# A change to a kernel

A Trainium2 kernel in raw Bass. Each change is traced through the code before it is run; then its result is given, and at the end why.

## The inputs

From the reference program:

~~~python
D_MODEL = 1024
BATCH = 1
SEQ = 512
DEPTH = 1
CHUNK = 64
D_MIX = D_MODEL
D_MLSTM = D_MIX // 2
N_MLSTM_HEADS = 4
DH_MLSTM = D_MLSTM // N_MLSTM_HEADS
CONV_W = 4
D_GMLP = D_MIX - D_MLSTM
N_GMLP_GROUPS = 8
DG_GMLP = D_GMLP // N_GMLP_GROUPS
GMLP_BLOCK = 128
D_IN = 4 * D_MLSTM + 2 * N_MLSTM_HEADS + 2 * D_GMLP
N_EXPERT_GROUPS = 4
EXPERTS_PER_GROUP = 8
N_EXPERTS = N_EXPERT_GROUPS * EXPERTS_PER_GROUP
TOP_K = 2
D_FF_EXPERT = 512
MOE_BLOCK = 128
EPS = 1e-6
DEPTH_2 = 2
N_MIXERS = 2
N_HGRN_LAYERS = (DEPTH_2 + 1) // 2
N_ATTN_LAYERS = DEPTH_2 // 2
HGRN_EXPAND = 128
HGRN_HEADS = D_MODEL // HGRN_EXPAND
HGRN_KEY_DIM = HGRN_EXPAND
HGRN_VAL_DIM = D_MODEL // HGRN_HEADS
HGRN_QK_WIDTH = HGRN_HEADS * HGRN_KEY_DIM
HGRN_V_WIDTH = HGRN_HEADS * HGRN_VAL_DIM
HGRN_IN_WIDTH = 2 * HGRN_QK_WIDTH + 2 * HGRN_V_WIDTH
HGRN_CHUNK = 64
ATTN_HEAD_DIM = 128
DILATED_GROUPS = ((128, 1), (512, 4), (2048, 16))
HEADS_PER_GROUP = 4
N_GROUPS = len(DILATED_GROUPS)
def setup_inputs(seed=0):
    out = dict(first_inputs(seed))
    for name, value in second_inputs(seed + 1).items():
        if name != "x":
            out[name + "_2"] = value
    return out
def setup_inputs(seed=0):
    import zlib
    import numpy as np
    out = dict(_drawn_inputs(seed))
    spreads = {}
    factors = {'b_igate': 64.0,
     'g_gmlp_v': 128.384,
     'b_spatial': 200.0,
     'b_router_group': 3.001,
     'b_router_expert': 3.042,
     'norm_mix_2': 3.174,
     'norm_ffn_2': 3.084,
     'hgrn_lb_logits_2': 2.816,
     'hgrn_out_norm_2': 4.092,
     'final_norm_2': 7.119}
    for name, (base, spread) in spreads.items():
        noise = np.random.default_rng([zlib.crc32(name.encode()), seed]).standard_normal(out[name].shape)
        drawn = base * np.exp(spread * noise) if base else spread * noise
        out[name] = __import__('jax').numpy.asarray(drawn.astype(out[name].dtype))
    for name, factor in factors.items():
        out[name] = (out[name] * factor).astype(out[name].dtype)
    return out
~~~

## The kernel

This version passes the check below. Parts that the changes do not touch are left out, as marked.

~~~python
from contextlib import ExitStack
import numpy as np
import concourse.bass as bass
from concourse import mybir
ALU = mybir.AluOpType
ACT = mybir.ActivationFunctionType
AX = mybir.AxisListType
F32 = mybir.dt.float32
F32R = mybir.dt.float32r
I32 = mybir.dt.int32
U32 = mybir.dt.uint32
P = 128
# ... lines 13 to 17 left out
H1 = 4
HALF = D // 2
NG = 8
NE = 32
# ... lines 22 to 52 left out
NPAIR = NE // 2
SHARED = NPAIR // 2
EXTRA = SHARED + 1
GROUPS = NPAIR + 1
# ... lines 57 to 69 left out
C_COLS, C_N = columns(("ident", P), ("ones", P), ("upper", P), ("strict", P), ("iota128", P), ("negmask", P),
                      ("sel", H1 * P), ("eps", 1), ("iota32", NE), ("lane", NE), ("limit", NE))
# ... lines 72 to 96 left out
def build(nc, x_in, weights_in, constants_in, phase1_in, phase2_in, phase3_in, out):
    with ExitStack() as ctx:
# ... lines 99 to 109 left out
        at_x = at_b + 28 * T * 4
        arena_end = at_x + 608
        ctx.enter_context(nc.sbuf_tensor("arena", [P, arena_end - arena_at], mybir.dt.uint8))
        def place(name, shape, at, dt=F32):
            return nc.alloc_sbuf_tensor_at(name, [P] + shape, dt, offset=at)
# ... lines 115 to 125 left out
        eps = cols(con, C_COLS, "eps")
# ... lines 127 to 152 left out
        small = place("small", [16, TB], at_a2 + 6 * KB2 + 64)
        y_tmp = place("y_tmp", [T], at_a2 + 7 * KB2)
        par2 = place("par2", [P2_N], at_par)
        xn = place("xn", [TB, D], at_b)
        x_rows = place("x_rows", [2, D], at_b + 8 * KB2)
        xe = place("xe", [KC, P], at_b + 12 * KB2)
        xe_extra = place("xe_extra", [KC, P], at_b)
        gate_extra, hid_extra = place("gate_extra", [FE], at_b + 2 * KB2), place("hid_extra", [FE], at_b + 3 * KB2)
        gate = place("gate", [FE], at_b + 16 * KB2)
        hid = place("hid", [FE], at_b + 17 * KB2)
        hid_t = place("hid_t", [4, P], at_b + 18 * KB2)
        y_rows = place("y_rows", [2, D], at_b + 20 * KB2)
        moe_w = [place(f"moe_w{s}", [UNIT], (at_raw if s < 8 else at_a - 8 * UNIT * 4) + s * UNIT * 4)
                 for s in range(PAIR_UNITS)]
        wr_hi = place("wr_hi", [KC, 36], at_b + 24 * KB2, F32R)
        wr_lo = place("wr_lo", [KC, 36], at_b + 24 * KB2 + 1152, F32R)
        logit_t = place("logit_t", [T], at_b + 16 * KB2)
        at_r = [at_a2]
        def over_scale(v):
            return over_slots[0:CAP, bass.ds(v, 1), 2:3].rearrange("p v c -> p (v c)").bitcast(F32)
        def overflowing(eng):
            eng.wait_ge(dest_ready, 1)
            return eng.value_load(over_int[0:1, N_OVER:N_OVER + 1]) > 0
        def tiny(name, shape, dt=F32):
            t = place(name, shape, at_r[0], dt)
            at_r[0] += -(-int(np.prod(shape)) * 4 // 32) * 32
            assert at_r[0] <= at_b
            return t
        rms2 = tiny("rms2", [8, TB])
        logit, gap = tiny("logit", [TB, 36]), tiny("gap", [TB, EG])
        in_group, chosen = tiny("in_group", [TB, EG]), tiny("chosen", [TB, EG, PER])
        le1, le2 = tiny("le1", [TB, PER]), tiny("le2", [TB, PER])
        first, second = tiny("first", [TB, PER]), tiny("second", [TB, PER])
        best = tiny("best", [8, TB])
        weight = tiny("weight", [2, TB])
        owns = tiny("owns", [2, TB, NE])
        both, row, lift = tiny("both", [TB, NE]), tiny("row", [TB, NE]), tiny("lift", [TB, NE])
        over = tiny("over", [TB, NE])
        n_over, over_end, over_start = tiny("n_over", [NE]), tiny("over_end", [NE]), tiny("over_start", [NE])
        is_first = tiny("is_first", [TB, NE])
        over_cmp, over_e = tiny("over_cmp", [N_OVER, NE]), tiny("over_e", [N_OVER])
        over_int = tiny("over_int", [N_OVER + 1], I32)
        before_all = tiny("before_all", [TB, NE])
        dest_f, dest = tiny("dest_f", [2, TB]), tiny("dest", [2, TB], I32)
        pairs = tiny("pairs", [TB, 2, 4], I32)
        slots = tiny("slots", [2, NPAIR], I32)
        slot_scale = tiny("slot_scale", [NPAIR])
        extra_slots = tiny("extra_slots", [4], I32)
        over_slots = tiny("over_slots", [N_OVER, 4], I32)
        seat_of, scale_hi = tiny("seat_of", [2, TB, 4]), tiny("scale_hi", [TB], F32R)
        in_pair = tiny("in_pair", [2 * TB, NPAIR])
        fullest, order_f = tiny("fullest", [NPAIR]), tiny("order_f", [NPAIR])
        is_shared, shared_experts = tiny("is_shared", [NPAIR]), tiny("shared_experts", [NE])
        order_int = tiny("order_int", [NPAIR], I32)
        by_pair_seat, by_round_seat, moved = [tiny(name, [4, NPAIR]) for name in ("by_pair_seat", "by_round_seat", "moved")]
# ... lines 208 to 213 stand in the diff
        square_out = [place(f"square_out{n}", [T], at_b + (22 + n) * KB2) for n in range(2)]
        y_pairs = [place(f"y_pairs{b}", [2, D], at_b + 20 * KB2 if b == 3 else at_a + 4 * b * KB2) for b in range(TB)]
        OVER_ROWS = (2 + N_OVER) * CAP
        token_rows = nc.dram_tensor("token_rows", [T, D], F32, kind="Internal").ap()
        pair_rows = nc.dram_tensor("pair_rows", [2 * T, D], F32, kind="Internal").ap()
        slot_table = nc.dram_tensor("slot_table", [OVER_ROWS, 4], I32, kind="Internal").ap()
        hs = place("hs", [KC, T], at_res)
        over_weights = place("over_weights", [4, UNIT], at_a)
        TABLE = OVER_ROWS * 4
        no_pairs = place("no_pairs", [48], at_x, I32)
        y_mark = place("y_mark", [8], at_x + 320, I32)
        par3 = place("par3", [P3_N], at_par)
        sq = [place(f"sq{n}", [T], at_b + (24 + n) * KB2) for n in range(2)]
        sq_acc = place("sq_acc", [T], at_b + 26 * KB2)
        rms = place("rms", [T], at_a2 + 2 * KB2)
        row_sum = place("row_sum", [TB, D], at_b)
        row_sq = [place(f"row_sq{b}", [D], at_b + at * KB2) for b, at in enumerate((8, 10, 16, 18))]
        late = place("late", [8, TB], at_x + 192)
        late_diag = [place(f"late_diag{n}", [TB, P], at_b + at * KB2) for n, at in enumerate((12, 24))]
        late_row = [place(f"late_row{n}", [T], at_b + at * KB2) for n, at in enumerate((14, 13))]
        share_diag = place("share_diag", [2, TB, P], at_b + 26 * KB2)
        o_hi = place("o_hi", [HH, T], at_b, F32R)
        o_lo = place("o_lo", [HH, T], at_b + 8 * KB2, F32R)
        fx = place("fx", [2, T], at_b + 16 * KB2)
        at_room = at_par
        assert P3_FIRST == 6 * T
        key = [place("key0", [2, T], at_b + 18 * KB2), place("key1", [2, T], at_con + C_COLS["upper"][0] * 4)]
        run = [place(f"run{n}", [2, T], at) for n, at in enumerate((at_b + 20 * KB2, at_room))]
        qry = [place(f"qry{n}", [2, T], at) for n, at in enumerate((at_b + 22 * KB2, at_room + 2 * KB2))]
        val = [place(f"val{n}", [TB, 256], at) for n, at in enumerate((at_b + 26 * KB2, at_room + 4 * KB2))]
        far_q = place("far_q", [T], at_b + 24 * KB2)
        far_k = place("far_k", [T], at_b + 25 * KB2)
        o_raw = place("o_raw", [HH, T], at_b)
        o_tmp = place("o_tmp", [HH, T], at_b + 8 * KB2)
        reset = place("reset", [T], at_b + 15 * KB2)
        ws = place("ws", [TB, T], at_a2)
        k_dec = [place(f"k_dec{n}", [T], at_a2 + (4 + 2 * n) * KB2) for n in range(2)]
        q_dec = [place(f"q_dec{n}", [T], at_a2 + (5 + 2 * n) * KB2) for n in range(2)]
        b_exp = place("b_exp", [2], at_x + 352)
        turn = place("turn", [8], at_x + 576)
        lbs = [place(f"lbs{n}", [KC], at_x + 384 + 32 * n) for n in range(6)]
        mix_gain = lbs[5]
        hid2_hi = place("hid2_hi", [FA, T], at_b, F32R)
        hid2_lo = place("hid2_lo", [FA, T], at_b + FA * KB2, F32R)
        f_gate = [place(f"f_gate{n}", [T], at_a2 + (4 + n) * KB2) for n in range(2)]
        f_hid = [place(f"f_hid{n}", [T], at_a2 + (6 + n) * KB2) for n in range(2)]
        prob = place("prob", [8192], at_b)
        vals = place("vals", [3, TB, AH * P], at_b + 16 * KB2)
        q_rot = [place(f"q_rot{n}", [T], at_a2 + n * KB2) for n in range(2)]
        k_rot = [place(f"k_rot{n}", [T], at_a2 + (2 + n) * KB2) for n in range(2)]
        r_cos = [place(f"r_cos{n}", [T], at_a2 + (4 + n) * KB2) for n in range(2)]
        r_sin = [place(f"r_sin{n}", [T], at_a2 + (6 + n) * KB2) for n in range(2)]
        ao_at = [(at_a2 + h * KB2, at_a2 + (AH + h) * KB2) for h in range(AH)]
        ao_at += [(at_b + (8 + 2 * h) * KB2, at_b + (9 + 2 * h) * KB2) for h in range(AH)]
        ao_at += [(at_b + 2 * h * KB2, at_b + (2 * h + 1) * KB2) for h in range(AH)]
        ao_hi = [place(f"ao_hi{i}", [T], at, F32R) for i, (at, _) in enumerate(ao_at)]
        ao_lo = [place(f"ao_lo{i}", [T], at, F32R) for i, (_, at) in enumerate(ao_at)]
        at_stat = at_par + P3_COLS["levels"][0] * 4
        at_stat += -at_stat % 32
        stat = [place(f"stat{g}", [TB, 8], at_stat + 128 * g) for g in range(3)]
        stat_turned = place("stat_turned", [TB, 8], at_stat + 384)
        share = place("share", [3, TB, AH], at_stat + 768)
        share_turned = place("share_turned", [TB, AH], at_stat + 960)
        top = place("top", [TB, AH], at_stat + 1152)
        den = place("den", [TB, AH], at_stat + 1216)
        r_col = place("r_col", [TB], at_stat + 1280)
        out_tile = [place(f"out_tile{b}", [D], at_a + 2 * b * KB2) for b in range(TB)]
        out_sq = [place(f"out_sq{n}", [T], at_a + (8 + n) * KB2) for n in range(TB)]
        out_rms = place("out_rms", [8, TB], at_a + 12 * KB2)
# ... lines 283 to 333 left out
        AFTER_MOE = 16 * NPAIR
# ... lines 335 to 366 left out
        rows_set = sem("rows_set")
        x_gathered = [sem("x_gathered0"), sem("x_gathered1")]
        y_free = [sem("y_free0"), sem("y_free1")]
# ... lines 370 to 375 left out
        STORED_FROM, LANDED_FROM = 16 * (NPAIR // 2 + 1), 16 * (NPAIR // 2)
# ... lines 377 to 380 left out
        pairs_stored, PAIRS_STORED = rows_set, 3
        hs_out, HS_OUT = logits_copied, TB
        diag_ready, DIAG_READY = owns_ready, 1
        late_ready, LATE_READY = narrow_hi, 2
        pre_ready, PRE_READY = xn_ready, 2 * TB
        n_acc, row_done = sem("n_acc"), sem("row_done")
        h_added = sem("h_added")
        lb_arg, lb_exp = sem("lb_arg"), sem("lb_exp")
        proj_ready, f_sig, f_ready, f_log, run_ready = (sem("proj_ready"), sem("f_sig"), sem("f_ready"), sem("f_log"),
                                                        sem("run_ready"))
        q_taken, v_taken, g_taken = sem("q_taken"), sem("v_taken"), sem("g_taken")
        set_up, gap_to_ref, lev_exp, k_ready, q_ready = (sem("set_up"), sem("gap_to_ref"), sem("lev_exp"),
                                                         sem("k_ready"), sem("q_ready"))
        lev_ready, lev_taken = sem("lev_ready"), sem("lev_taken")
        far_exp, far_kq, far_ready, far_taken = sem("far_exp"), sem("far_kq"), sem("far_ready"), sem("far_taken")
        o_sum, o_sq, o_gated, o_ss, o_root, o_ready, o_hi_ready, o_lo_ready = [
            sem(n) for n in ("o_sum", "o_sq", "o_gated", "o_ss", "o_root", "o_ready", "o_hi_ready", "o_lo_ready")]
        f_scaled, f_gated, F_GATED_FROM = sem("f_scaled"), set_up, 5
        r_ready, r_turned, r_col_ready = soft_arg, g_turned, wsp_ready
        f_silu, f_prod, f_hi, f_lo = sem("f_silu"), sem("f_prod"), sem("f_hi"), sem("f_lo")
        v_ready, rope_mul, rope_ready, sc_ready, sc_max, sc_gap, sc_exp, sc_sum = [
            sem(n) for n in ("v_ready", "rope_mul", "rope_ready", "sc_ready", "sc_max", "sc_gap", "sc_exp", "sc_sum")]
        share_arg, share_exp, share_ready = sem("share_arg"), sem("share_exp"), sem("share_ready")
        p_ready, p_turned, pt_ready, ao_sum, ao_hi_ready, ao_lo_ready = [
            sem(n) for n in ("p_ready", "p_turned", "pt_ready", "ao_sum", "ao_hi_ready", "ao_lo_ready")]
        fin_root, fin_ready = sem("fin_root"), sem("fin_ready")
        block = ctx.enter_context(nc.Block())
        STREAM_END = N_UNITS
        @block.sync
        def _(sp):
            sp.dma_start(res[:], x_in.rearrange("(b p) d -> p b d", p=P)).then_inc(x_landed, 16)
            sp.dma_start(con[:], constants_in).then_inc(con_landed, 16)
            sp.dma_start(par1[:], phase1_in).then_inc(con_landed, 16)
            for n in range(RAW):
                sp.dma_start(raw[:, n], weights_in[n]).then_inc(raw_landed[n], 16)
            for n in range(RAW, U_MOE):
                sp.wait_ge(lo_ready, n + 1 - RAW)
                sp.dma_start(raw[:, n % RAW], weights_in[n]).then_inc(raw_landed[n % RAW], 16)
            for j in range(PER_EXPERT):
                for b in range(2):
                    s = 2 * j + b
                    if s < RAW:
                        sp.wait_ge(lo_ready, U_MOE - RAW + s + 1)
                    elif s == RAW:
                        sp.wait_ge(unit_used, U_MOE)
                    elif s == 8:
                        sp.wait_ge(logits_ready, TB)
                    sp.dma_start(moe_w[s][:], weights_in[U_MOE + PER_EXPERT * b + j]).then_inc(raw_landed[s], 16)
            sp.wait_ge(order_ready, ORDER_READY + 1)
            with sp.Fori(1, NPAIR) as i:
                first_unit = sp.value_load(order_int[0:1, bass.ds(i, 1)]) * PAIR_UNITS + U_MOE
                for j in range(PER_EXPERT):
                    for b in range(2):
                        s = 2 * j + b
                        sp.wait_ge(unit_used, i * PAIR_UNITS + (U_MOE + s + 1 - PAIR_UNITS))
                        sp.dma_start(moe_w[s][:], weights_in[bass.ds(first_unit + (PER_EXPERT * b + j), 1)]
                                     .rearrange("u p n -> p (u n)")).then_inc(raw_landed[s], 16)
            for j in range(RAW):
# ... lines 439 to 444 stand in the diff
            def stream(first, end):
                with sp.Fori(first, end) as i:
                    for j in range(RAW):
                        sp.wait_ge(lo_ready, i * RAW + (nth(U_HG) + j + 1 - RAW))
                        sp.dma_start(raw[:, j], weights_in[bass.ds(i * RAW + (U_EXTRA + j), 1)].rearrange("u p n -> p (u n)")) \
                            .then_inc(raw_landed[j], 16)
            turns = (U_QKV + 18 - U_HG) // RAW
            stream(1, turns)
            for j in range(RAW):
                n = turns * RAW + j
                sp.wait_ge(lo_ready, nth(U_HG) + n + 1 - RAW)
                sp.dma_start(raw[:, j], weights_in[U_EXTRA + n]).then_inc(raw_landed[j], 16)
                g = 1 + j // 2
                if j % 2 == 0:
                    sp.wait_ge(v_ready, 4 * g)
                    sp.dma_start(v_rows[g - 1].rearrange("(b p) d -> p b d", p=P), vals[:, g]).then_inc(v_stored, 16)
                else:
                    sp.wait_ge(v_stored, AFTER_MOE + 16 * g)
                    sp.dma_start(vals[:, g], v_rows[g - 1].rearrange("(p b) d -> p b d", b=TB)).then_inc(v_back, 16)
            stream(turns + 1, (N_UNITS - U_HG) // RAW)
            for b in range(TB):
                sp.wait_ge(fin_ready, b + 1)
                sp.dma_start(out[b * P:(b + 1) * P, :], out_tile[b][:]).then_inc(out_stored[b % 2], 16)
            for n in range(2):
                sp.wait_ge(out_stored[n], AFTER_MOE + 32)
        @block.tensor
        def _(pe):
            def unit_wait(n):
                pe.wait_ge(hi_ready, nth(n) + 1)
                pe.wait_ge(lo_ready, nth(n) + 1)
            def product(out_ap, a_hi, a_lo, b_hi, b_lo, first, last):
                nc.tensor.matmul(out_ap, a_hi, b_hi, start=first, stop=False)
                nc.tensor.matmul(out_ap, a_hi, b_lo, start=False, stop=False)
                return nc.tensor.matmul(out_ap, a_lo, b_hi, start=False, stop=last)
            def feature_chunk(out_ap, s, m, after=None, halfway=None):
                for k in range(KC):
                    if halfway is not None and k == 4:
                        halfway()
                    if after is not None:
                        if after and k == 4:
                            norm(after)
                        normed(after, k)
                    w = slice(k * 256 + m * P, k * 256 + m * P + P)
                    mm = product(out_ap, w_hi[:, s, w], w_lo[:, s, w], u_hi[:, k], u_lo[:, k], k == 0, k == KC - 1)
                return mm
            def token_chunk(out_ap, s, tokens):
                for k in range(KC):
                    w = slice(k * 256, k * 256 + 256)
                    mm = product(out_ap, u_hi[:, k, tokens], u_lo[:, k, tokens], w_hi[:, s, w], w_lo[:, s, w],
                                 k == 0, k == KC - 1)
                return mm
            pe.wait_ge(con_landed, 32)
            pe.wait_ge(xs_ready, TB)
            for c in range(KC):
                if c >= 4:
                    pe.wait_ge(u_lo_ready, c - 3)
# ... lines 501 to 676 left out
            for n in range(2 * TB):
                if n % TB == 0:
                    pe.wait_ge(seats_ready, SEATS_READY + n // TB + 1)
                mm = nc.tensor.matmul(bank[7][:, 0:4 * NPAIR], at_seat[:, n], of_pair[:, n].rearrange("p c g -> p (c g)"),
# ... lines 681 to 782 left out
            expert_round(GROUPS - 1, NPAIR - 1, None)
# ... lines 784 to 1080 left out
                for n, (b, s) in enumerate(tiles):
                    mm = nc.tensor.transpose(bank[at + n // 4][:, n % 4 * P:n % 4 * P + P], pr[:, b, s * P:s * P + P], ident)
                mm.then_inc(p_turned, 1)
            def weigh_values(i):
                g, h = HEADS[i] // AH, HEADS[i] % AH
                pr, tiles = probability_tiles(HEADS[i])
                pe.wait_ge(pt_ready, i + 1)
                if g:
                    pe.wait_ge(v_back, AFTER_MOE + 16 * g)
                else:
                    pe.wait_ge(v_ready, 10 + 2 * (h // 2))
                if i >= 2:
                    pe.wait_ge(ao_lo_ready, i - 1)
                flat = pr.rearrange("p b s -> p (b s)")
                for n, (b, s) in enumerate(tiles):
                    from_block = b - 1 + s if g == 0 and b else b
                    mm = nc.tensor.matmul(bank[6 + i % 2][:, b * P:b * P + P], vals[:, g, from_block, h * P:h * P + P],
                                          flat[:, n * P:n * P + P], start=s == 0, stop=s == 1 or not (g == 0 and b))
                mm.then_inc(ao_sum, 1)
            for vu in range(6):
                n = U_QKV + 12 + vu
                unit_wait(n)
                if vu < 2:
                    pe.wait_ge(rope_mul, 22 + 2 * vu)
                else:
                    pe.wait_ge(v_ready, 2 * vu - 2)
                for b in range(TB):
                    to = bank[2 * (vu % 2) + b // 2]
                    for k in range(KC):
                        w = slice(k * 256, k * 256 + 256)
                        mm = product(to[:, b % 2 * 256:b % 2 * 256 + 256], tokens_of(u_hi, k, b),
                                     tokens_of(u_lo, k, b), w_hi[:, n % 2, w], w_lo[:, n % 2, w], k == 0, k == KC - 1)
                    if b == TB - 1:
                        mm.then_inc(unit_used, 1)
                    s = TB * vu + b
                    if s == 1:
                        attention_scores(5)
                    for i in weigh_at(s):
                        weigh_values(i)
                    for i in turn_at(s):
                        turn_probabilities(i)
            weigh_values(3 * AH - 2)
            weigh_values(3 * AH - 1)
            def head_ready(c):
                pe.wait_ge(ao_hi_ready, c + 1)
                pe.wait_ge(ao_lo_ready, c + 1)
            out_rows(U_AO, 3 * AH, lambda c: (ao_hi[c][:], ao_lo[c][:]), head_ready)
            ffn(1, U_FF1)
        @block.scalar
        def _(act):
            steps = Count(act_step)
            def chain(instruction):
                act.wait_ge(act_step, steps.mark(instruction))
            def split(n):
                act.wait_ge(raw_landed[n % RAW], (AFTER_MOE if n >= U_HG else 0) + 16 * (nth(n) // RAW + 1))
# ... lines 1136 to 1141 stand in the diff
                    act.wait_ge(sq_ready, b)
                nc.scalar.activation(junk[:], res[:, b], ACT.Square, accum_out=small[:, 0, b:b + 1]).then_inc(sq_ready, 1)
            act.wait_ge(rms_arg, 1)
            nc.scalar.activation(small[:, 2], small[:, 1], ACT.Sqrt).then_inc(root_ready, 1)
            act.wait_ge(con_landed, 32)
            nc.scalar.activation(wif_hi[:], cols(par1, P1_COLS, "w_if").rearrange("p (k c) -> p k c", k=KC), ACT.Copy) \
                .then_inc(narrow_hi, 1)
            split(0)
            for c in range(KC):
                act.wait_ge(turned, c + 1)
                nc.scalar.activation(u_hi[:, c], bank[c % 4][:], ACT.Copy,
                                     scale=cols(par1, P1_COLS, "n1g")[:, c:c + 1]).then_inc(u_hi_ready, 1)
            for n in range(N_IN):
                split(n + 1)
                for half in range(2):
                    q = 2 * n + half
                    ready = (in_ready, n + 1) if half == 0 else (unit_used, n + 1)
                    if q < 8:
                        act.wait_ge(in_conv, q + 1)
                        nc.scalar.activation(qk[:, q], qk[:, q], ACT.Silu).then_inc(qk_ready, 1)
                        continue
                    act.wait_ge(*ready)
                    if n in (4, 5):
                        dst = vg[:, 2 * half:2 * half + 2, (n - 4) * 256:(n - 4) * 256 + 256]
                        src, f = bank[q % 4][:].rearrange("p (b c) -> p b c", b=2), ACT.Gelu_apprx_tanh
                    elif n in (6, 7):
                        dst = ug[:, 2 * half:2 * half + 2, (n - 6) * 256:(n - 6) * 256 + 256]
                        src, f = bank[q % 4][:].rearrange("p (b c) -> p b c", b=2), ACT.Gelu_apprx_tanh
                    elif n in (8, 9):
                        dst = so[:, 2 * half:2 * half + 2, (n - 8) * 256:(n - 8) * 256 + 256]
                        src, f = bank[q % 4][:].rearrange("p (b c) -> p b c", b=2), ACT.Sigmoid
                    else:
                        h = 2 * (n - 10)
                        dst = vm[:, 2 * half:2 * half + 2, h * VH:(h + 2) * VH].rearrange("p b (h c) -> p b h c", c=VH)[:, :, :, 0:P]
                        src, f = bank[q % 4][:].rearrange("p (b h c) -> p b h c", b=2, h=2), ACT.Copy
                    if q == 22:
                        act.wait_ge(gated_ready, H1)
                        for b in range(TB):
                            nc.scalar.activation(gate_sq[b][:], ug[:, b], ACT.Square).then_inc(gated_sq, 1)
                    if q == 23:
                        act.wait_ge(gated_arg, GATED_ARG)
                        nc.scalar.activation(gate_root[:], gate_sum[:], ACT.Sqrt).then_inc(gated_root, 1)
                    nc.scalar.activation(dst, src, f).then_inc(in_act, 1)
                if n == 1:
                    act.wait_ge(soft_arg, 1)
                    chain(nc.scalar.activation(r_e[0:H1, :], r_e[0:H1, :], ACT.Exp))
                    nc.scalar.activation(r_e[0:H1, :], r_e[0:H1, :], ACT.Ln, bias=1.0).then_inc(soft_log, 1)
                if n == 3:
                    act.wait_ge(rows_ready, 1)
                    nc.scalar.activation(e_neg_m[0:H1, :], e_neg_m[0:H1, :], ACT.Exp, scale=-1.0).then_inc(em_ready, 1)
                if n == 5:
                    act.wait_ge(in_act, 4)
                    for b in range(TB):
                        if b:
                            act.wait_ge(sq_ready, TB + b)
                        nc.scalar.activation(y_tmp[:], vg[:, b], ACT.Square, accum_out=small[:, 4, b:b + 1]) \
                            .then_inc(sq_ready, 1)
                if n == 7:
                    act.wait_ge(rms_arg, 2)
                    nc.scalar.activation(small[:, 6], small[:, 5], ACT.Sqrt).then_inc(root_ready, 1)
            def mixed_hi(h):
                act.wait_ge(z_turned, h + 1)
                nc.scalar.activation(u_hi[:, h], bank[6][:], ACT.Copy, scale=cols(par1, P1_COLS, "g_ml")[:, h:h + 1]) \
                    .then_inc(ym_hi, 1)
            for h in range(H1 + 1):
                if h < H1:
                    act.wait_ge(dec_arg, 4 * h + 4)
                    for j in range(TB):
                        d = dec_at(j, j * P, T)
# ... lines 1211 to 1216 stand in the diff
                    nc.scalar.activation(u_hi[:, 3 + h], bank[7][:], ACT.Copy, scale=cols(par1, P1_COLS, "g_gm")[:, h - 1:h]) \
                        .then_inc(yg_hi, 1)
                    act.wait_ge(z_arg, h)
                    nc.scalar.activation(z_root[:], z_sum[:], ACT.Sqrt).then_inc(z_rooted, 1)
                if h >= 2:
                    mixed_hi(h - 2)
            mixed_hi(H1 - 1)
            for n in range(U_OUT, U_OUT + N_OUT - 1):
                split(n + 1)
            def row_half_square(half, b):
                act.wait_ge(res1_ready, TB * half + b + 1)
                n = TB * half + b
                if n >= 2:
                    act.wait_ge(sq_ready, 2 * TB + n - 1)
                nc.scalar.activation(square_out[n % 2][:], res[:, b, half * 512:half * 512 + 512], ACT.Square,
                                     accum_out=rms2[:, half, b:b + 1]).then_inc(sq_ready, 1)
            def turned_hi(b):
                act.wait_ge(turned, KC + 4 + b + 1)
                nc.scalar.activation(u_hi[:, 4:8, b * P:b * P + P], bank[4 + b][:].rearrange("p (c t) -> p c t", c=4), ACT.Copy) \
                    .then_inc(u_hi_ready, 1)
            def copy_logits(b):
                act.wait_ge(logits_ready, b + 1)
                nc.scalar.activation(logit_t[0:36, b * P:b * P + P], bank[b][0:36, 0:P], ACT.Copy) \
                    .then_inc(logits_copied, 1)
            for b in range(TB):
                row_half_square(0, b)
            act.wait_ge(wr_scaled, WR_SCALED + 1)
            nc.scalar.activation(wr_hi[:], cols(par2, P2_COLS, "w_r").rearrange("p (k c) -> p k c", k=KC), ACT.Copy) \
                .then_inc(narrow_hi, 1)
            for c in range(4):
                act.wait_ge(turned, KC + c + 1)
                nc.scalar.activation(u_hi[:, c], bank[c][:], ACT.Copy).then_inc(u_hi_ready, 1)
            for b in range(TB):
                turned_hi(b)
                row_half_square(1, b)
                if b:
                    copy_logits(b - 1)
            act.wait_ge(rms_arg, 3)
            nc.scalar.activation(rms2[:, 2], rms2[:, 0], ACT.Sqrt, scale=1.0 / D, bias=eps).then_inc(root_ready, 1)
            copy_logits(TB - 1)
            act.wait_ge(router_arg, 1)
            nc.scalar.activation(gap[:], gap[:], ACT.Exp).then_inc(router_exp, 1)
            act.wait_ge(router_arg, 2)
            nc.scalar.activation(best[:, 5], best[:, 4], ACT.Exp).then_inc(router_exp, 1)
            def expert_tokens():
                nc.scalar.activation(xe[:, 0:4], bank[0][:].rearrange("p (c t) -> p c t", c=4), ACT.Copy).then_inc(xe_left, 1)
            act.wait_ge(xe_turned, 1)
            expert_tokens()
            act.wait_ge(lb_arg, 1)
            nc.scalar.activation(lb_tile, lb_tile, ACT.Exp).then_inc(lb_exp, 1)
            def gate_rows(count, scale, gate=gate, n=2):
                act.wait_ge(unit_used, count)
                nc.scalar.activation(gate[:], bank[n][:], ACT.Silu, scale=scale).then_inc(silu_ready, 1)
            def next_tokens(e):
                act.wait_ge(xe_turned, e + 1)
# ... lines 1272 to 1276 left out
            def result_left(b, y_from, counted, count):
                act.wait_ge(y_free[b], y_from)
# ... lines 1279 to 1309 left out
            expert_round(GROUPS - 1, U_EXTRA - PAIR_UNITS, 0, 16 * (GROUPS // 2 + 1), True, slot_scale[:, NPAIR - 1:NPAIR])
# ... lines 1311 to 1348 left out
            nc.scalar.activation(late[:, 4:6], late[:, 2:4], ACT.Sqrt).then_inc(root_ready, 1)
# ... lines 1350 to 1375 left out
            def root(k):
                act.wait_ge(n_sum, 2 + k)
                nc.scalar.activation(rms[:], bank[4][:], ACT.Sqrt, scale=1.0 / D, bias=eps).then_inc(n_root, 1)
# ... lines 1379 to 1402 left out
            def recurrent_work(beat):
# ... lines 1404 to 1419 left out
                if square_at(beat):
                    p, hh = square_at(beat)
                    act.wait_ge(o_ss, 2 * p + hh + 1)
                    nc.scalar.activation(o_tmp[:, 2 * p + hh], bank[7][:], ACT.Sqrt, scale=1.0 / P, bias=eps).then_inc(o_root, 1)
# ... lines 1424 to 1468 left out
            def ffn(l, u0):
# ... lines 1470 to 1518 left out
                for b in range(TB):
# ... lines 1520 to 1523 left out
                    nc.scalar.activation(out_rms[:, 3, b:b + 1], out_rms[:, 1, b:b + 1], ACT.Sqrt, scale=1.0 / D,
# ... lines 1525 to 1582 left out
        def _(dve):
# ... lines 1584 to 1829 left out
            nc.vector.tensor_tensor(of_pair[:], in_pair[:].unsqueeze(2).to_broadcast([P, 2 * TB, 4, NPAIR]),
                                    seat_of[:].rearrange("p k b c -> p (k b) c").unsqueeze(3)
                                    .to_broadcast([P, 2 * TB, 4, NPAIR]), ALU.mult)
# ... lines 1833 to 1847 left out
            late_pairs = slice(2, NPAIR)
# ... lines 1849 to 1851 left out
            chain(nc.vector.tensor_tensor(fullest[:, late_pairs], fullest[:, late_pairs],
                                          best[:, 7, 0:1].to_broadcast([P, NPAIR - 2]), ALU.is_equal))
            pair_index = cols(con, C_COLS, "iota32")[:, 0:NPAIR]
# ... lines 1855 to 1857 left out
            chain(nc.vector.tensor_tensor(is_shared[:, late_pairs], fullest[:, late_pairs],
                                          best[:, 7, 0:1].to_broadcast([P, NPAIR - 2]), ALU.is_equal))
# ... lines 1860 to 1864 left out
            seats_of = bank[7][:, 0:4 * NPAIR].rearrange("p (c g) -> p c g", c=4)
            nc.vector.tensor_scalar(slots[:, :, 0:2], seats_of[:, 0:2, 0:2], float(NO_PAIR), None, ALU.add).then_inc(slots_ready, 1)
            spread = is_shared[:].unsqueeze(1).to_broadcast([P, 4, NPAIR])
            chain(nc.vector.tensor_copy(by_pair_seat[:], seats_of))
            chain(nc.vector.tensor_tensor(by_round_seat[:], by_pair_seat[:, :, SHARED:SHARED + 1].to_broadcast([P, 4, NPAIR]),
# ... lines 1870 to 1880 left out
            chain(nc.vector.tensor_copy(shared_experts[:].rearrange("p (g l) -> p g l", l=2),
                                        is_shared[:].unsqueeze(2).to_broadcast([P, NPAIR, 2])))
# ... lines 1883 to 1948 left out
            def result_right(b, y_from, counted, count):
                dve.wait_ge(y_free[b], y_from)
# ... lines 1951 to 1981 left out
            expert_round(GROUPS - 1, U_EXTRA - PAIR_UNITS, 0, 16 * (GROUPS // 2 + 1), True, slot_scale[:, NPAIR - 1:NPAIR])
# ... lines 1983 to 2307 left out
        @block.gpsimd
        def _(pool):
            nc.gpsimd.memset(no_pairs[:], NO_PAIR).then_inc(rows_set, 1)
            pool.wait_ge(rows_set, 1)
            pool.dma_start(slot_table.rearrange("(p n) c -> p (n c)", p=P), no_pairs[:, 0:TABLE // P]).then_inc(table_written, 16)
            for b in range(2):
                pool.dma_start(y_mark[b:b + 1, :], no_pairs[b:b + 1, 0:8]).then_inc(y_free[b], 16)
            pool.wait_ge(yg_ready, H1)
            pool.wait_ge(ym_ready, H1)
            pool.dma_start(par2[:], phase2_in).then_inc(params_landed, 16)
            pool.wait_ge(params_landed, 16)
            pool.dma_start(par3[:, P3_FIRST:], phase3_in[:, P3_FIRST:]).then_inc(params_landed, 16)
            nc.gpsimd.memset(x_rows[:], 0.0).then_inc(rows_set, 1)
            for half in range(2):
                for b in range(TB):
                    pool.wait_ge(res1_ready, TB * half + b + 1)
                    c = slice(half * 512, half * 512 + 512)
                    nc.gpsimd.tensor_tensor(xn[:, b, c], res[:, b, c], cols(par2, P2_COLS, "n2g")[:, c], ALU.mult).then_inc(xn_ready, 1)
                    if half:
                        pool.wait_ge(xn_ready, TB + b + 1)
                        pool.dma_start(token_rows[b * P:b * P + P], xn[:, b]).then_inc(slots_landed, 16)
            pool.wait_ge(rows_set, 2)
            pool.wait_ge(slots_landed, 16 * TB)
            pool.wait_ge(slots_ready, SLOTS_READY + 1)
            def column(kind, e):
                if e == EXTRA:
                    return extra_slots[:, kind:kind + 1]
                r = e if e < EXTRA else e - 1
                return slots[:, kind, r:r + 1]
            def gather(e):
                nc.gpsimd.indirect_dma_start(
                    out=x_rows[:, e % 2], out_offset=None, in_=token_rows,
                    in_offset=bass.IndirectOffsetOnAxis(ap=column(0, e), axis=0),
                    bounds_check=T - 1, oob_is_err=False).then_inc(x_gathered[e % 2], 16)
            gather(0)
            gather(1)
            pool.wait_ge(slots_ready, SLOTS_READY + 2)
            pool.wait_ge(table_written, 16)
            pool.wait_ge(dest_ready, 1)
            for b in range(TB):
                for k in range(2):
                    nc.gpsimd.indirect_dma_start(
                        out=slot_table, out_offset=bass.IndirectOffsetOnAxis(ap=dest[:, k, b:b + 1], axis=0),
                        in_=pairs[:, b, k], in_offset=None, bounds_check=OVER_ROWS - 1, oob_is_err=False).then_inc(table_written, 16)
            pool.wait_ge(table_written, 16 + 16 * 2 * TB)
            pool.dma_start(extra_slots[:], slot_table[0:P]).then_inc(slots_landed, 16)
            pool.dma_start(over_slots[0:CAP], slot_table[P:].rearrange("(v s) c -> s v c", s=CAP)).then_inc(slots_landed, 16)
            pool.wait_ge(slots_landed, 16 * (TB + 2))
            for e in range(GROUPS):
                if e + 2 < GROUPS:
                    pool.wait_ge(xe_turned, e + 1)
                    gather(e + 2)
                pool.wait_ge(y_left, e + 1)
                pool.wait_ge(y_right, e + 1)
                nc.gpsimd.indirect_dma_start(
# ... lines 2363 to 2371 stand in the diff
                    nc.gpsimd.indirect_dma_start(
                        out=x_rows[0:CAP, 0], out_offset=None, in_=token_rows,
                        in_offset=bass.IndirectOffsetOnAxis(ap=over_slots[0:CAP, v, 0:1], axis=0),
                        bounds_check=T - 1, oob_is_err=False).then_inc(over_x, 16)
                    pool.wait_ge(over_products, v * 4 + 2)
                    pool.dma_start(over_weights[:, 0:2], weights_in[bass.ds(at_unit + 4, 2)].rearrange("u p n -> p u n"))                         .then_inc(over_w, 16)
                    pool.wait_ge(over_copies, v * 4 + 4)
                    nc.gpsimd.indirect_dma_start(
                        out=pair_rows, out_offset=bass.IndirectOffsetOnAxis(ap=over_slots[0:CAP, v, 1:2], axis=0),
                        in_=y_rows[0:CAP, 0], in_offset=None, bounds_check=2 * T - 1, oob_is_err=False).then_inc(over_stored, 16)
                    pool.wait_ge(over_stored, v * 16 + 16)
            nc.gpsimd.memset(y_mark[:], 0).then_inc(pairs_stored, 1)
            pool.wait_ge(u_lo_ready, 3 * KC)
            for tile in (k_dec[0], k_dec[1], q_dec[0], q_dec[1], ws):
                nc.gpsimd.memset(tile[:], 0.0).then_inc(set_up, 1)
            pool.wait_ge(late_ready, LATE_READY + 2)
            for c in range(KC):
                nc.gpsimd.tensor_tensor(hs[:, c], hs[:, c], late_row[1][:], ALU.mult).then_inc(h0_ready, 1)
            def level_gaps(p, hh, n):
                w, order, now = 64 >> n, order_of((p, hh, n)), run[(p + 1) % 2]
                if n == 0:
                    pool.wait_ge(run_ready, 2 * p + hh + 1)
                if order >= 2:
                    pool.wait_ge(k_ready, order - 1)
                    pool.wait_ge(q_ready, order - 1)
                r3 = now[:, hh].rearrange("p (n t) -> p n t", t=2 * w)
                x3 = fx[:, order % 2].rearrange("p (n t) -> p n t", t=2 * w)
                ref = r3[:, :, w - 1:w].to_broadcast([P, T // (2 * w), w])
                nc.gpsimd.tensor_tensor(x3[:, :, 0:w], ref, r3[:, :, 0:w], ALU.subtract)
                nc.gpsimd.tensor_tensor(x3[:, :, w:], r3[:, :, w:], ref, ALU.subtract).then_inc(gap_to_ref, 1)
            def level_queries(p, hh, n):
                w, order = 64 >> n, order_of((p, hh, n))
                pool.wait_ge(q_taken, 2 * p + hh + 1)
                pool.wait_ge(lev_exp, order + 1)
                if order >= 2:
                    pool.wait_ge(lev_ready, taken_of(level_before(p, hh, n)) + 1)
                def view(ap):
                    return ap.rearrange("p (n t) -> p n t", t=2 * w)[:, :, w:]
                nc.gpsimd.tensor_tensor(view(q_dec[order % 2][:]), view(fx[:, order % 2]), view(qry[(p + 1) % 2][:, hh]), ALU.mult) \
                    .then_inc(q_ready, 1)
            for beat in range(FIRST_LEVEL - 2, 64 + FIRST_LEVEL):
                if level_at(beat + 1):
                    level_queries(*level_at(beat + 1))
                if level_at(beat + 3):
                    level_gaps(*level_at(beat + 3))
                if beat == 62:
                    pool.wait_ge(o_sum, HH - 2)
                    pool.dma_start(par3[:, 0:P3_LATE], phase3_in[:, 0:P3_LATE]).then_inc(params_landed, 16)
            def add_squares(k):
                for c in range(1, 7):
                    pool.wait_ge(n_sq, KC * k - KC + c + 1)
                    if c == 1:
                        nc.gpsimd.tensor_tensor(sq_acc[:], sq[0][:], sq[1][:], ALU.add).then_inc(n_acc, 1)
                    else:
                        pool.wait_ge(n_acc, 6 * k - 6 + c - 1)
                        nc.gpsimd.tensor_tensor(sq_acc[:], sq_acc[:], sq[c % 2][:], ALU.add).then_inc(n_acc, 1)
# ... lines 2428 to 2523 left out
def constants():
# ... lines 2525 to 2528 left out
    return pack(C_COLS, C_N, {
        "ident": s == t, "upper": s <= t, "strict": s < t, "ones": np.ones((P, P)), "iota128": np.broadcast_to(np.arange(P), (P, P)),
        "negmask": np.where(s <= t, 0, NEG), "sel": sel.reshape(H1, -1), "eps": np.full((P, 1), EPS),
# ... lines 2532 to 2589 left out
~~~

## The check

Each version is built for the chip and then run in the instruction-level simulator with its race detector on. The run must end, and the outputs must be finite and agree with the reference within bounds. A version can fail by a data race, a semaphore race, a deadlock, NaN or inf, wrong values, a read of memory that it has not written, or a refusal by the build. The simulator fills memory that was never written with NaN and refuses most reads of bytes that still belong to an earlier tile. The race detector takes semaphore waits and drains, with what follows from them, as order. Queue order serves between TensorE's matmuls and transposes, except in the row-tile case below; on another engine it does not order a compute instruction's write after an earlier compute instruction's read, whatever the distance. It also counts as data races, when nothing orders them, two engines on one PSUM bank and 32-partition quadrant, reads included; two matmuls from different row tiles of one tiling mode into one bank and quadrant; and two Pool instructions in which different Q7 cores both read or both write the same 16 partitions, the cores being counted from each operand's start partition. A wait on an engine's compute instruction covers its earlier compute instructions. Most reads of SBUF or PSUM bytes last written under another tensor's name are refused, padding included.

## Change 1, to the kernel above

~~~diff
--- before.py
+++ after.py
@@ -208,6 +208,7 @@
         first_limit, first_lift = tiny("first_limit", [NE]), tiny("first_lift", [NE])
         n_general = tiny("n_general", [NE])
         seat = tiny("seat", [2 * TB])
+        root_warm = tiny("root_warm", [1])
         owned = tiny("owned", [2, TB, NE])
         at_seat = place("at_seat", [2 * TB, P], at_b + 20 * KB2, F32R)
         of_pair = place("of_pair", [2 * TB, 4, NPAIR], at_b + 19 * KB2, F32R)
@@ -439,6 +440,8 @@
                 sp.wait_ge(unit_used, U_EXTRA - PAIR_UNITS + j + 1)
                 sp.dma_start(raw[:, j], weights_in[U_EXTRA + j]).then_inc(raw_landed[j], 16)
             sp.wait_ge(pairs_stored, PAIRS_STORED)
+            for b in range(2):
+                sp.wait_ge(y_free[b], 16 * (NPAIR // 2 + 2 - b))
             for b in range(TB):
                 sp.dma_start(y_pairs[b][:], pair_rows[2 * P * b:2 * P * (b + 1)].rearrange("(p k) d -> p k d", k=2)) \
                     .then_inc(y_landed[b], 16)
@@ -1136,6 +1139,7 @@
                 if n >= 2:
                     act.wait_ge(unit_used, n - 1)
                 nc.scalar.activation(w_hi[:, n % 2], raw[:, n % RAW], ACT.Copy).then_inc(hi_ready, 1)
+            nc.scalar.activation(root_warm[:], eps, ACT.Sqrt)
             act.wait_ge(x_landed, 16)
             for b in range(TB):
                 if b:
@@ -1211,6 +1215,7 @@
                         last = nc.scalar.activation(d, d, ACT.Exp)
                     last.then_inc(dec_ready, 1)
                 if h:
+                    nc.scalar.activation(root_warm[:], eps, ACT.Sqrt)
                     act.wait_ge(z_ready, h)
                     nc.scalar.activation(z_sq[:], z[(h - 1) % 2][:], ACT.Square).then_inc(z_squared, 1)
                     act.wait_ge(gate_turned, GATE_TURNED + h)
@@ -2363,9 +2368,9 @@
                     out=pair_rows, out_offset=bass.IndirectOffsetOnAxis(ap=column(1, e), axis=0),
                     in_=y_rows[:, e % 2], in_offset=None, bounds_check=2 * T - 1, oob_is_err=False) \
                     .then_inc(y_free[e % 2], 16)
-            for b in range(2):
-                pool.wait_ge(y_free[b], 16 * (NPAIR // 2 + 2 - b))
             with pool.If(overflowing(pool)):
+                for b in range(2):
+                    pool.wait_ge(y_free[b], 16 * (NPAIR // 2 + 2 - b))
                 for v in range(N_OVER):
                     at_unit = pool.value_load(over_int[0:1, v:v + 1]) * PER_EXPERT + U_MOE
                     pool.dma_start(over_weights[:], weights_in[bass.ds(at_unit, 4)].rearrange("u p n -> p u n"))                         .then_inc(over_w, 16)
~~~

### Trace

1. The hunks in order.
   - The `root_warm` tile, `[1]` fp32, takes 32 bytes in the `tiny` run and moves `owned` up.
   - SP gains two `y_free[b]` waits after `pairs_stored`.
   - ACT gains a Sqrt of `eps` into `root_warm` at its head, before `act.wait_ge(x_landed, 16)`.
   - ACT gains the same Sqrt under `if h:`, before `act.wait_ge(z_ready, h)`, for h = 1 to 4.
   - On Pool the two `y_free` waits move from before `pool.If(overflowing(pool))` to inside it.

2. Space and address. `tiny` rounds 4 bytes up to 32 and asserts `at_r[0] <= at_b`. The printed sizes before `root_warm` sum to roughly 11 to 12.5 KB, depending on `N_OVER`, which is left out. `owned` adds 1024 bytes. `q_dec[1]` ends 8 * 2048 = 16384 bytes past `at_a2`, but the assignment of `at_b` is left out. The growth is small.

3. Does `root_warm` alias a live phase-1 tile? `small` occupies `at_a2` + 12352 to 12608. With `N_OVER` = 22 the tile would start at 12512, in row 10 of `small`, while the printed ACT lines use rows 0, 1, 2, 4, 5 and 6. With `N_OVER` of 20 or less it would lie below `small`. The count and most other phase-1 tiles are in omitted lines, so nothing is concluded.

4. Pool waits, counts. `GROUPS` is 17, e = 0..16. Buffer 0 gets one mark and nine scatters: 16 * 10 = 160. Buffer 1 gets one mark and eight scatters: 16 * 9 = 144. The waits ask for 16 * (8 + 2 - b), so 160 and 144. SP now waits for both full totals before loading `y_pairs`. The DRAM reads of `pair_rows` and the reuse of `y_rows` by `y_pairs[3]` are therefore behind every scatter.

5. Pool waits, the non-overflow path. `memset(y_mark[:], 0)` can now follow scatters still in flight. It writes only `y_mark`, last written by the two head DMAs on `y_free`. `result_left` holds `act.wait_ge(y_free[b], y_from)`, and Pool waits for `y_left` at e + 1. The printed part does not give every `y_from`, yet buffer b cannot be rewritten while a scatter reads it, so a wait past the mark sits in that chain.

6. Does a later Pool write hit the scatters' index tile? `slots` lies under the `k_dec` and `q_dec` area. Their memsets stand behind `pool.wait_ge(u_lo_ready, 3 * KC)`. That split comes from the hidden state, which needs the `y_pairs` loads, which SP issues after its new waits. The producing lines are partly omitted; the data dependency is the visible reason. On the overflow path Pool still takes both waits before touching `over_weights` or `y_rows`.

7. Could SP deadlock? The increments come from Pool scatters issued before the memset that raises `pairs_stored`. None needs a later SP instruction, so both waits end.

8. The ACT head. Printed order: the body of `split`, then `nc.scalar.activation(root_warm[:], eps, ACT.Sqrt)`, then `act.wait_ge(x_landed, 16)`. `eps = cols(con, C_COLS, "eps")` is a column of `con`. Who writes it? `sp.dma_start(con[:], constants_in).then_inc(con_landed, 16)`, SP's second DMA. Does ACT wait for it first? Its wait `act.wait_ge(con_landed, 32)` comes after four squares and the `rms_arg` wait. Above the new line stand only function definitions and the `Count` setup, with no wait executed. Even the `x_landed` wait comes afterwards, and it covers `res` only.

9. Is there another order between that DMA and this read? The Trainium skill's overview says engines run in parallel and synchronise only through semaphores, and its DMA page says only the full completion count shows that data has landed. ACT has consumed no semaphore, and SP waits on nothing from ACT before issuing. The DMA write and the ACT read of `con` are unordered both ways. In time, SP issues this DMA behind the `res` load and ACT has nothing ahead of its read, so the read probably also finds NaN fill. That no one reads `root_warm` does not order the access to `con`.

10. The `if h:` Sqrt. By then ACT has passed `con_landed` 32, so `eps` is in place. Its repeated writes to `root_warm` are separated by `z_squared` and `z_arg`: a wait on the square covers the earlier Sqrt. This site adds no fault of its own on the printed lines.

11. Ranking. The moved `y_free` waits hold, and the address question stays open. The head Sqrt reads `con` with no order against the load that writes it, on every schedule. A read of unwritten fill is the same fault's other face and depends on timing. The forecast is a data race on `con`.

Verdict before the run: it fails with a data race (chance of passing: 4 in 100).

### Result

The version read memory that it had not written, or went out of bounds.

~~~text
RuntimeError: Attempt to read data for sbuf tensor con_53 (id: 11) accessed memory that's uninitialized
~~~

## Trying a fix

Steps 8 and 9 found it: `con` in the message is the tile that holds `eps`, and the head Sqrt reads it before any wait on `con_landed`. A repair that keeps the head Sqrt must supply an input already written. A Pool memset does so without tying the warm-up to the loads.

~~~diff
--- before.py
+++ after.py
@@ -1140,5 +1140,6 @@
                     act.wait_ge(unit_used, n - 1)
                 nc.scalar.activation(w_hi[:, n % 2], raw[:, n % RAW], ACT.Copy).then_inc(hi_ready, 1)
-            nc.scalar.activation(root_warm[:], eps, ACT.Sqrt)
+            act.wait_ge(rows_set, 1)
+            nc.scalar.activation(root_warm[:], root_warm[:], ACT.Sqrt)
             act.wait_ge(x_landed, 16)
             for b in range(TB):
@@ -2313,4 +2314,5 @@
         @block.gpsimd
         def _(pool):
+            nc.gpsimd.memset(root_warm[:], 1.0)
             nc.gpsimd.memset(no_pairs[:], NO_PAIR).then_inc(rows_set, 1)
             pool.wait_ge(rows_set, 1)
~~~

The wait for `rows_set` at 1 covers the `no_pairs` memset and the earlier `root_warm` memset on Pool, so the head Sqrt reads a written 1.0. No `rows_set` count changes, and its second increment comes after Pool's own wait for the first. The open risk is the address: with `N_OVER` = 22, `root_warm` covers part of row 10 of `small`, whose users may stand in left-out lines. Chance of passing: 72 in 100.

The patched version failed with a data race.

~~~text
RaceCondition: Single-core race (core 0)
WRITE(root_warm_162) without proper synchronization with prior op WRITE(z1_74) which is DVE instruction #142, but this WRITE is only synchronized with DVE instructions through #138.
Prior Instruction I-11552 : DVE TensorTensor out=[dt.float32@z1_74_set+256:[[512, 128], [1, 256]]] in=[dt.float32@bank5_set:[[512, 128], [129, 2], [1, 128]], dt.float32@so_59_set+1152:[[2048, 128], [512, 2], [1, 128]]] op=AluOpType.mult  update:S[z_ready]++1
Current Instruction I-9730 : ACT Activation out=[dt.float32@root_warm_162_set:[[1, 128], [1, 1]]] in=[dt.float32@con_53_set+1280:[[1377, 128], [1, 1]], 0, 1, 0] func=ActivationFunctionType.Sqrt 
~~~

### A second try, on top of the first

The uninitialised read of `con` is gone; the run now shows a second fault that it hid. The message names an ACT Sqrt whose output is `root_warm` and whose input is `con`, so it is the one under `if h:`. Its write overlaps the earlier DVE multiply into `z1`, which raises `z_ready`; ACT has followed DVE only through #138, and that multiply is #142. The Sqrt stands before `act.wait_ge(z_ready, h)`, and would also overwrite a value of `z1`. The line `root_warm = tiny("root_warm", [1])` set this off: it puts the tile in the router's run from `at_a2`, whose bytes phase 1 still uses. Waiting first would still spoil `z1`. A repair that keeps the Sqrt needs bytes idle when it writes. The start of `b_exp`, at `at_x + 352`, likely is idle, since `b_exp` stands among the last phase's tiles.

~~~diff
--- before.py
+++ after.py
@@ -209,5 +209,5 @@
         n_general = tiny("n_general", [NE])
         seat = tiny("seat", [2 * TB])
-        root_warm = tiny("root_warm", [1])
+        root_warm = place("root_warm", [1], at_x + 352)
         owned = tiny("owned", [2, TB, NE])
         at_seat = place("at_seat", [2 * TB, P], at_b + 20 * KB2, F32R)
~~~

The tile leaves the `at_a2` run, so it no longer meets `z1` or `small`, and `owned` returns to its old address. In the printed code only `b_exp` shares the new bytes, and it is used long after the last Sqrt of head 4. No space is added and no count changes. What remains is a phase 1 tile in left-out lines on those bytes, or a use of `b_exp` that the detector sees as unordered. Chance of passing: 83 in 100.

The patched version passed the check.

The run confirms that the patched version passes; that version was not run on a chip. The patch cures both faults. The head Sqrt now waits for two Pool memsets, and no longer reads `con`. The forecast states that `b_exp` "is used long after the last Sqrt", but no printed line uses `b_exp`, so that timing is a guess at left-out lines. That no phase 1 tile in left-out lines uses those bytes is not shown by the printed code either; only the passing run supports it. The `y_free` move passed too, though no run tested it alone.

## Why change 1 failed

For the head Sqrt the check's rule decides: no read of memory that has not been written. Before the change, the printed reads of `con` on ACT stood behind `act.wait_ge(con_landed, 32)`.

The second fault has another rule. Two engines may not write the same bytes without a wait between them, and placing a tile by offset does not reserve its bytes: another placed tile may use them too. Before the change, the tile at that offset of the `tiny` run was `owned`, a router tile, and no Sqrt wrote there during the head loop. Waiting for `z_ready` before the Sqrt would order the two writes, but the Sqrt would still overwrite a value of `z1` before `z_sq` is computed from it. Another address cures both.

On a chip the early read would give an arbitrary square root in `root_warm`, which no printed line reads, so this fault is likely harmless there (not run).

The trace in hindsight. Steps 8 and 9 found the head line, the tensor and the absent wait. Step 11 went wrong in the form of the failure: it put "a data race on `con`" first and called the unwritten read "the same fault's other face", dependent on timing. The printed order argued otherwise: ACT reads with nothing ahead of it, while SP first issues the `res` load and then `con`.

Step 10 missed the second fault. It asked whether `eps` was in place and whether the writes to `root_warm` were ordered among themselves, but not who else uses those bytes. Step 3 had raised that question and compared the address with `small` alone; it rightly concluded nothing, yet the tile that collided was another one, placed in left-out lines. Step 11 kept the question open, but the forecast gave it no share.

Step 2's lower figure of 11 KB was unsupported. The printed sizes before `root_warm` give 9152 bytes plus the `N_OVER` tiles; at 22 they give 12512, as step 3 says.

The `y_free` move cleared in steps 4 to 7 stands unchanged in the patched version, which passed.

To carry over. When a dummy activation is added to warm a table, check both of its operands even if its result is unused: that the input has been written and waited for at that point, and that the output's bytes belong to no tile in use there. If a load is not yet issued by then, expect the unwritten read to be reported before the race.
